# A change to a kernel

A Trainium2 kernel in Tile. Each change is traced through the code before it is run; then its result is given, and at the end why.

## The inputs

From the reference program:

~~~python
D_MODEL = 1024
BATCH = 1
SEQ = 512
DEPTH = 2
GRID_W = 64
CTX_LEN = 256
EPS = 1e-6
NEG = -1e30
Q_BLOCK = 128
ROPE_DIM = 64
ROPE_THETA = 10000.0
A_HEADS = 8
A_KV_HEADS = 2
A_HEAD_DIM = ROPE_DIM
A_WINDOW = 128
B_HEADS = 4
B_HEAD_DIM = ROPE_DIM
C_HEADS = 4
C_Q_RANK = 256
C_KV_RANK = 128
C_NOPE_DIM = 128
C_ROPE_DIM = ROPE_DIM
C_V_DIM = 128
D_HEADS = 8
D_HEAD_DIM = 64
D_WIN_ROWS = 8
D_WIN_COLS = 16
MIX_EVEN = A_HEADS * A_HEAD_DIM + B_HEADS * 2 * B_HEAD_DIM
MIX_ODD = C_HEADS * C_V_DIM + D_HEADS * D_HEAD_DIM
EVEN_SPLITS = (A_HEADS * A_HEAD_DIM, A_KV_HEADS * A_HEAD_DIM, A_KV_HEADS * A_HEAD_DIM, B_HEADS * 2 * B_HEAD_DIM, B_HEADS * 2 * B_HEAD_DIM, B_HEADS * 2 * B_HEAD_DIM, MIX_EVEN)
ODD_SPLITS = (C_Q_RANK, C_KV_RANK, C_ROPE_DIM, D_HEADS * D_HEAD_DIM, D_HEADS * D_HEAD_DIM, D_HEADS * D_HEAD_DIM, MIX_ODD)
IN_EVEN = sum(EVEN_SPLITS)
IN_ODD = sum(ODD_SPLITS)
HEAD_DIM = 64
LRU_WIDTH = 512
LRU_BLOCKS = 8
LRU_BLOCK = LRU_WIDTH // LRU_BLOCKS
def setup_inputs(seed=0):
    out = dict(first_inputs(seed))
    for name, value in second_inputs(seed + 1).items():
        if name != "x":
            out[name + "_2"] = value
    return out
def setup_inputs(seed=0):
    import zlib
    import numpy as np
    out = dict(_drawn_inputs(seed))
    spreads = {}
    factors = {'ev_norm_g': 6.452,
     'ev_b_ada': 2.707,
     'ev_a_sink': 8.0,
     'ev_b_lambda': 8.0,
     'ev_b_subln_g': 7.434,
     'od_norm_g': 8.0,
     'od_b_ada': 4.064,
     'od_c_q_norm_g': 8.0,
     'od_c_kv_norm_g': 8.0,
     'od_d_rpb': 8.0,
     'l0_norm_mix_2': 3.319,
     'l0_norm_ffn_2': 4.245,
     'l0_mod_b_2': 3.597,
     'l0_conv_b_2': 8.0,
     'l0_lru_ba_2': 8.0,
     'l0_lru_bx_2': 8.0,
     'l0_cmp_pe_k_2': 8.0,
     'l0_cmp_w1_k_2': 4.308,
     'l0_cmp_w2_k_2': 4.307,
     'l1_norm_mix_2': 5.349,
     'l1_norm_ffn_2': 4.345,
     'l1_mod_b_2': 5.687}
    for name, (base, spread) in spreads.items():
        noise = np.random.default_rng([zlib.crc32(name.encode()), seed]).standard_normal(out[name].shape)
        drawn = base * np.exp(spread * noise) if base else spread * noise
        out[name] = jnp.asarray(drawn.astype(out[name].dtype))
    for name, factor in factors.items():
        out[name] = (out[name] * factor).astype(out[name].dtype)
    return out
~~~

## The kernel

This version passes the check below. Parts that the changes do not touch are left out, as marked.

~~~python
import math
from contextlib import ExitStack
import numpy as np
import concourse.bass as bass
import concourse.tile as tile
from concourse import mybir
from concourse._compat import with_exitstack
F32 = mybir.dt.float32
F32R = mybir.dt.float32r
I32 = mybir.dt.int32
AF = mybir.ActivationFunctionType
ALU = mybir.AluOpType
AX = mybir.AxisListType
PSUM = bass.MemoryType.PSUM
P = 128
D = 1024
KT = D // P
S = 512
L = 256
NB = S // P
NEG = -1e30
# ... lines 22 to 38 left out
class Net:
    def __init__(self, ctx, tc, d, out):
        self.ctx, self.tc, self.nc, self.d, self.out = ctx, tc, tc.nc, d, out
        self.flip = 0
        self.fq, self.due, self.pend = [], 0.0, None
        self.pw = 772
        pool = lambda name, bufs, **kw: ctx.enter_context(tc.tile_pool(name=name, bufs=bufs, reuse_waits="tile", **kw))
# ... lines 46 to 51 left out
        self.psS = pool("psS", 2, space=PSUM)
        self.psT = pool("psT", 2, space=PSUM)
        self.psM = pool("psM", 2, space=PSUM)
    def mark(self, name, tiles):
        pass
    def slot(self):
        return self.xp.tile([P, S], F32, tag="x", name="x")
    def S(self):
        return self.psS.tile([P, 1024], F32, tag="S", name="psS")
    def raw(self):
        return self.wp.tile([P, 1024], F32, tag="raw", name="raw", bufs=4)
    def T(self):
        return self.psT.tile([P, 512], F32, tag="T", name="psT")
    def M(self):
        return self.psM.tile([P, 512], F32, tag="M", name="psM")
# ... lines 67 to 71 left out
    def copy(self, out, in_):
        self.flip ^= 1
        if self.flip:
            self.nc.scalar.activation(out, in_, AF.Copy)
        else:
            self.nc.vector.tensor_copy(out, in_)
# ... lines 78 to 86 left out
        raw = self.raw()
# ... lines 88 to 92 left out
    def mm3(self, out, lhs, rhs, start, stop):
        mm = self.nc.tensor.matmul
        (lh, ll), (rh, rl) = lhs, rhs
        mm(out, lhsT=lh, rhs=rh, start=start, stop=False)
        mm(out, lhsT=lh, rhs=rl, start=False, stop=False)
        mm(out, lhsT=ll, rhs=rh, start=False, stop=stop)
    def proj(self, outs, w, hs, m=P, nk=KT, k0=0, total=KT):
        H, Lo = w
        for k in range(nk):
            lhs = (H[:, k * m:(k + 1) * m], Lo[:, k * m:(k + 1) * m])
            for o, h in zip(outs, hs):
# ... lines 104 to 118 left out
    def bcast_rows(self, out, y, n):
        for b in range(n):
            self.nc.tensor.matmul(out[:, b * P:(b + 1) * P], lhsT=y[:, b:b + 1].to_broadcast([P, P]), rhs=self.ident,
                                  start=True, stop=True)
    def sumsq(self, acc, k, x, c0):
# ... lines 124 to 128 left out
        else:
            sq = self.slot()[:, :n]
            nc.scalar.activation(sq, x, AF.Square)
            nc.vector.tensor_add(a, a, sq)
    def colsum(self, acc):
        nb = acc.shape[-1] // P
        ss = self.T()[:, :nb]
# ... lines 136 to 147 left out
    def scaled(self, xs, bc, s, sh, out, c0, perm=False):
# ... lines 149 to 151 left out
        for k in range(KT):
            t = self.slot()[:, :n]
# ... lines 154 to 167 left out
    def out_proj(self, wload, parts, last, update, done, total=KT):
# ... lines 169 to 176 left out
        whole, split = parts
        for m in range(KT - last):
            chunk(m, whole)
        for p in split:
            for m in range(KT - last, KT):
                chunk(m, [p])
            done(p[0])
    def silu_cols(self, name, cols):
        nc = self.nc
        st = self.cp.tile([P, KT, 32], F32, tag=name, name=name)
        nc.gpsimd.memset(st, 0.0)
        for i, c in enumerate(cols):
            th = self.sp.tile([P, 8], F32, tag="th", name="th")
            nc.scalar.activation(th, self.vec(c), AF.Tanh, scale=0.5)
            nc.vector.scalar_tensor_tensor(th, th, 1.0, self.vec(c), op0=ALU.add, op1=ALU.mult)
            nc.vector.tensor_scalar(st[:, :, i], th, 0.5, None, op0=ALU.mult)
        return st
    def gemv(self, pre, chunks):
        nc = self.nc
        first = pre in ("ev", "od")
        W = self.d[pre + ("_w_ada" if first else "_mod_w")]
        st, ncond, dst = (self.st1, 2, self.mods[pre]) if first else (self.st2, 1, self.mods[pre])
        bias = self.vec(pre + ("_b_ada" if first else "_b"))
        def item(m):
            raw = self.raw()
            nc.sync.dma_start(out=raw, in_=W[m])
            ps = self.M()[:, :P]
            for k in range(KT):
                j = k % 4
                nc.tensor.matmul(ps[32 * j:32 * j + 32, :], lhsT=st[:, k, :], rhs=raw[:, k * P:(k + 1) * P],
                                 start=(k < 4), stop=(k >= 4))
            self.gtail()
            i = m % 4
            if not i:
                self.gsb = self.gp.tile([P, 4 * P], F32, tag="gsb", name="gsb")
            self.copy(self.gsb[:, i * P:(i + 1) * P], ps)
            if i == 3:
                self.gpend = lambda sb=self.gsb: tail(m - 3, sb)
        def tail(m, sb):
            tr = self.T()
            for i in range(4):
                nc.tensor.transpose(tr[:, i * P:(i + 1) * P], sb[:, i * P:(i + 1) * P], self.ident)
            v = tr.rearrange("p (c j r) -> p c r j", c=4, j=4)[:, :, 0:ncond, :]
            o = dst[:, m:m + 4, :]
            nc.vector.tensor_reduce(out=o, in_=v, op=ALU.add, axis=AX.X)
            nc.vector.tensor_add(o, o, bias[:, m:m + 4].unsqueeze(2).to_broadcast([P, 4, ncond]))
        return [(0.55, lambda m=m: item(m)) for m in chunks]
    def gtail(self):
        if self.gpend is not None:
            self.gpend()
            self.gpend = None
    def queue(self, *work):
        self.fq += work
    def load(self):
        return sum(c for c, _ in self.fq)
    def fill(self, budget):
        self.due += budget
        while self.fq and self.due > 0:
            self.pop()
    def pop(self):
        c, f = self.fq.pop(0)
        f()
        self.due -= c
# ... lines 240 to 245 stand in the diff
        self.gtail()
        self.due = 0.0
    def step(self, second):
        if self.pend is not None:
            self.pend()
        self.pend = second
    @staticmethod
    def mix(a, b):
        out, n = [], 0
        for i, x in enumerate(a):
            out.append(x)
            m = (i + 1) * len(b) // len(a)
            out += b[n:m]
            n = m
        return out + b[n:]
    def scale_cols(self, name, g, mod, c0, cond):
        s = self.cp.tile([P, KT], F32, tag=name, name=name)
        self.nc.vector.scalar_tensor_tensor(s, mod[:, c0:c0 + KT, cond], 1.0, g, op0=ALU.add, op1=ALU.mult)
        return s
    def rope(self, t, ps, c0, perm):
        nc = self.nc
        m, n = t.shape
        r = self.slot()[:m, :n]
        nc.vector.stream_shuffle(r, ps, mask=ROT)
        if perm:
            v = lambda a: a.rearrange("p (c r) -> p c r", r=8)
            w = lambda a: a.rearrange("p (r c) -> p c r", r=8)[:, c0 // 8:(c0 + n) // 8]
        else:
            v, w = lambda a: a, lambda a: a[:, c0:c0 + n]
        nc.vector.tensor_mul(v(t), v(ps), w(self.cos[:m]))
        nc.gpsimd.tensor_mul(v(r), v(r), w(self.sin[:m]))
        nc.vector.tensor_add(t, t, r)
    def stack(self, st, t, c0, scale):
        n = t.shape[-1]
        for i in range(2):
            a, b = slice(64 * i, 64 * i + 64), slice(64 - 64 * i, 128 - 64 * i)
            h, l = st[i][a, c0:c0 + n], st[i][b, c0:c0 + n]
            self.split(t[a], h, l, scale)
    def stacks(self, pool, n):
        return [pool.tile([P, n], F32R, tag="qst", name="qst") for _ in range(2)]
    def dups(self, pool, n, heads=2):
        return [[pool.tile([P, n], F32R, tag="kdup", name="kdup") for _ in range(2)] for _ in range(heads)]
    def dup(self, kd, t, c0):
        n = t.shape[-1]
        for i, (h, l) in enumerate(kd):
            a = slice(64 * i, 64 * i + 64)
            self.split(t[a], h[a, c0:c0 + n], l[a, c0:c0 + n])
    def spread(self, kd):
        for i, hl in enumerate(kd):
            a, b = slice(64 * i, 64 * i + 64), slice(64 - 64 * i, 128 - 64 * i)
            for t in hl:
                self.nc.gpsimd.dma_start(out=t[b], in_=t[a])
    def scores(self, out, q, k, c0, c1):
        mm = self.nc.tensor.matmul
        mm(out, lhsT=q, rhs=k[0][:, c0:c1], start=True, stop=False)
        mm(out, lhsT=q, rhs=k[1][:, c0:c1], start=False, stop=True)
    def soft_masked(self, ps, mask, w, l, init, sink=None):
        nc = self.nc
        p = self.ap.tile([P, self.pw], F32, tag="P", name="P")
        m = self.sp.tile([P, 1], F32, tag="m", name="m", bufs=8)
        e = w
        if sink is not None:
# ... lines 308 to 313 left out
    def soft(self, ps, w, l):
        nc = self.nc
        p = self.ap.tile([P, self.pw], F32, tag="P", name="P")
        m = self.sp.tile([P, 1], F32, tag="m", name="m", bufs=8)
# ... lines 318 to 320 left out
    def pv(self, items):
        nc = self.nc
        for g in range(0, len(items), 4):
            grp = items[g:g + 4]
            n = len(grp) * P
            tr = self.T()
            for i, it in enumerate(grp):
                nc.tensor.transpose(tr[:, i * P:(i + 1) * P], it[0], self.ident)
            pt = self.slot()
            self.copy(pt[:, :n], tr[:, :n])
            for i, it in enumerate(grp):
                nc.tensor.matmul(it[2], lhsT=it[1], rhs=pt[:, i * P:(i + 1) * P], start=it[3], stop=it[4])
# ... lines 333 to 336 left out
    def cut(hs, c0, n):
        return [(h[:, c0:c0 + n], l[:, c0:c0 + n]) for h, l in hs]
    def parts(self, wap, groups, sink, m=P):
        st = {}
        def part(i):
            if not i:
                st["w"] = self.loadw(wap)
            h, c0 = groups[i]
            ps = self.M()[:m, :h[0][0].shape[-1]]
            self.proj([ps], st["w"], [h], m=m)
            sink(c0, ps)
        return [(0.01015 * h[0][0].shape[-1], lambda i=i: part(i)) for i, (h, _) in enumerate(groups)]
    def tok_v(self, outs, wname, hs, res):
        st = {}
        def part(half, tb):
# ... lines 352 to 354 left out
            h, c0 = hs[tb]
# ... lines 356 to 363 left out
            self.copy(outs[tb][:, half * 256:half * 256 + 256], ps)
# ... lines 365 to 367 left out
    def setup(self):
# ... lines 369 to 371 left out
        self.ident = cp.tile([P, P], F32, tag="ident", name="ident")
        nc.sync.dma_start(out=self.ident, in_=d["ident"])
# ... lines 374 to 381 left out
    def even(self):
        nc, d, tc = self.nc, self.d, self.tc
        self.x_es = self.ctx.enter_context(ExitStack())
        with ExitStack() as es:
            pool = lambda name, bufs: es.enter_context(tc.tile_pool(name=name, bufs=bufs, reuse_waits="tile"))
# ... lines 387 to 389 left out
            self.xp = self.y_es.enter_context(tc.tile_pool(name="tmp", bufs=6, reuse_waits="tile"))
            self.yp = self.y_es.enter_context(tc.tile_pool(name="y32", bufs=8, reuse_waits="tile"))
# ... lines 392 to 397 left out
            acc, cacc = self.slot(), self.slot()
# ... lines 399 to 425 left out
            self.xp = self.x_es.enter_context(tc.tile_pool(name="x", bufs=13, side="right", reuse_waits="tile"))
            self.cx_es = ExitStack()
            cxp = self.cx_es.enter_context(tc.tile_pool(name="cx", bufs=8, reuse_waits="tile"))
            acc, cacc = self.slot(), cxp.tile([P, L], F32, tag="cacc", name="cacc", bufs=1)
# ... lines 430 to 436 left out
            def update(m, key, ps):
                if key == "x":
                    x = self.x[m] = self.slot()
# ... lines 440 to 459 left out
    def even_attn(self, hx, hc, mod):
# ... lines 461 to 463 left out
        hs = [(hx, 0), (hc, S)]
        hs_tok = [(hx, tb * P) for tb in range(NB)] + [(hc, tb * P) for tb in range(L // P)]
        with ExitStack() as es:
            pool = lambda name, bufs, e=es: e.enter_context(tc.tile_pool(name=name, bufs=bufs, reuse_waits="tile"))
            self.ap = pool("attn", 5)
            tpool = pool("evt", 2)
# ... lines 470 to 476 left out
            def roped(c0, ps):
                if c0 >= S:
                    return ps
                t = tpool.tile([P, S], F32, tag="t", name="t")
                self.rope(t, ps, c0, False)
                return t
            def q_parts(key, wap):
                def sink(c0, ps):
                    if not c0:
                        R[key, "st"] = self.stacks(qp, S + L)
                    self.stack(R[key, "st"], roped(c0, ps), c0, 0.125)
                return self.parts(wap, hs, sink)
            def k_parts(key, wap, kp):
# ... lines 490 to 495 left out
                return self.parts(wap, hs, sink)
            def g_parts(key, wap):
# ... lines 498 to 503 left out
                return self.parts(wap, hs, sink)
# ... lines 505 to 514 left out
            def v_sink(c0, ps):
                n = ps.shape[-1]
                t = tpool.tile([P, S], F32, tag="t", name="t")[:, :n]
                nc.scalar.activation(t, ps, AF.Copy)
                tr = self.T()
                for c in range(n // P):
                    nc.tensor.transpose(tr[:, c * P:(c + 1) * P], t[:, c * P:(c + 1) * P], self.ident)
                self.copy(va[:, c0 // P:(c0 + n) // P, :], tr[:, :n])
            self.queue(*k_parts("A", wi[0], kpA), *self.parts(wi[1], hs, v_sink))
            for j in range(2):
                self.queue(*q_parts(("A", j), wi[2 + 2 * j]), *g_parts(("A", j), wi[3 + 2 * j]))
            self.need(R, ("A", 0))
            def a_first(j, n):
                if n < NB:
                    lo, hi = max(0, n - 1) * P, min(NB, n + 2) * P
# ... lines 530 to 535 left out
                for i in range(2):
# ... lines 537 to 542 left out
                    if n >= NB:
# ... lines 544 to 567 left out
            for j in range(4):
                self.need(R, ("A", j))
                if 0 < j < 3:
                    self.queue(*q_parts(("A", j + 1), wi[4 + 2 * j]), *g_parts(("A", j + 1), wi[5 + 2 * j]))
                if j == 3:
                    self.queue(*q_parts(("B", 0), wi[10]), *g_parts(("B", 0), wi[12]))
# ... lines 574 to 576 left out
                for n in range(NB + 2):
# ... lines 578 to 584 left out
            def b_parts(h):
                return (q_parts(("B", h), wi[10 + 3 * h]) + k_parts(("B", h), wi[11 + 3 * h], kpB)
# ... lines 587 to 602 left out
            def b_first(h, n):
                kn = 6 if n < NB else 2
# ... lines 605 to 608 left out
                for i in range(2):
                    q = R[("B", h), "st"][i][:, n * P:(n + 1) * P]
                    sc = self.S()
                    if n < NB:
# ... lines 613 to 618 left out
            def b_second(h, n, y, sq, kn, w, ls, pr):
# ... lines 620 to 631 left out
                if n == NB + 1:
                    bc = self.rstd_rows(sq, 1.0 / P)
                    nc.vector.tensor_mul(y, y, bc)
            for h in range(4):
# ... lines 636 to 640 left out
                for n in range(NB + 2):
# ... lines 642 to 649 left out
    def soft_sink(self, ps, w, l, nsink):
        nc = self.nc
        p = self.ap.tile([P, self.pw], F32, tag="P", name="P")
        m = self.sp.tile([P, 1], F32, tag="m", name="m", bufs=8)
        e = self.sp.tile([P, 1], F32, tag="e", name="e", bufs=8)
# ... lines 655 to 660 left out
    def odd(self):
        nc, d, tc, c1 = self.nc, self.d, self.tc, self.c1
        with ExitStack() as es:
            pool = lambda name, bufs, e=es: e.enter_context(tc.tile_pool(name=name, bufs=bufs, reuse_waits="tile"))
# ... lines 665 to 670 left out
            tpool = pool("odt", 2, esM)
# ... lines 672 to 675 left out
            hs = [(hx, 0), (hc, S)]
# ... lines 677 to 679 left out
            def g_parts(j, wap):
# ... lines 681 to 684 left out
                return self.parts(wap, hs[:1], sink)
            mp = pool("mla", 1, esM)
            mp2 = pool("mla2", 2, esM)
            def small_norm(srcs, gains, n, dim, tag):
                acc = self.ap.tile([P, self.pw], F32, tag="P", name="P")[:, :n]
                nc.scalar.activation(acc, srcs[0], AF.Square)
                for t in srcs[1:]:
                    sq = self.slot()
# ... lines 693 to 703 left out
            ckv = self.ap.tile([P, self.pw], F32, tag="P", name="P")[:, :S + L]
# ... lines 705 to 708 left out
            def cq_sink(i):
                def sink(_, ps):
                    R["cq", i] = self.slot()
# ... lines 712 to 716 left out
            def kr_sink(c0, ps):
                if not c0:
                    t = tpool.tile([P, S], F32, tag="t", name="t")[:64]
# ... lines 720 to 725 left out
            def vm_part(tb):
# ... lines 727 to 732 left out
                self.copy(vm[tb], ps)
            qscale = 192.0 ** -0.5
            def qp_part(h):
# ... lines 736 to 739 left out
                t = tpool.tile([P, S], F32, tag="t", name="t")
# ... lines 741 to 761 left out
            pk, pr = self.parts(wi[0], hs[:1], ckv_sink), self.parts(d["od_w_kr"], hs[:1], kr_sink, m=64)
            self.queue(*pk, *pr, *self.parts(wi[1], hs[:1], cq_sink(0)), *self.parts(wi[2], hs[:1], cq_sink(1)),
                       *self.parts(wi[0], hs[1:], ckv_sink), *self.parts(d["od_w_kr"], hs[1:], kr_sink, m=64))
            self.queue(*[(0.65, lambda tb=tb: vm_part(tb)) for tb in range(6)], *m_parts(0))
            self.need(R, 0)
            def m_first(h, n):
# ... lines 768 to 771 left out
                mm = nc.tensor.matmul
                for c0, c1_ in ((0, S), (S, S + L)):
                    o = sc[:, c0:c1_]
                    mm(o, lhsT=qh[:, sl], rhs=knh[:, c0:c1_], start=True, stop=False)
                    mm(o, lhsT=qh[:, sl], rhs=knl[:, c0:c1_], start=False, stop=False)
                    mm(o, lhsT=ql[:, sl], rhs=knh[:, c0:c1_], start=False, stop=False)
                    mm(o, lhsT=qpe[:, sl], rhs=krd[0][0][:, c0:c1_], start=False, stop=False)
                    mm(o, lhsT=qpe[:, sl], rhs=krd[0][1][:, c0:c1_], start=False, stop=True)
# ... lines 780 to 789 left out
            for h in range(4):
# ... lines 791 to 793 left out
                for n in range(NB):
# ... lines 795 to 810 left out
            def q_parts(j, wap):
                def sink(_, ps):
                    R["q", j] = self.stacks(qp, S)
                    self.stack(R["q", j], ps, 0, 0.125)
                return self.parts(wap, hs[:1], sink)
            def k_parts(j, wap):
# ... lines 817 to 822 left out
                return self.parts(wap, hs, sink)
# ... lines 824 to 834 left out
            def d_parts(j):
                return ([(0.0, lambda: bias_part(j))] + q_parts(j, wi[7 + 3 * j]) + k_parts(j, wi[8 + 3 * j])
                        + g_parts(4 + j, wi[9 + 3 * j]))
            def d_first(j, n):
                lo, hi = max(0, n - 1) * P, min(NB, n + 2) * P
# ... lines 840 to 871 left out
            self.queue(*self.tok_v(vd, "od_w_vd", [(hx, tb * P) for tb in range(NB)] + [(hc, tb * P) for tb in range(L // P)],
                                   R), *d_parts(0))
            for j in range(4):
# ... lines 875 to 877 left out
                for n in range(NB):
# ... lines 879 to 889 left out
            self.cp = self.x_es.enter_context(tc.tile_pool(name="const2", bufs=1, side="right", reuse_waits="tile"))
# ... lines 891 to 900 left out
            def update(m, key, ps):
# ... lines 902 to 907 left out
                sq = self.slot()[:, :n]
# ... lines 909 to 937 left out
    def ffn(self, pre, h, gate, done):
        nc, d, tc = self.nc, self.d, self.tc
        NF = 22
        with ExitStack() as es:
            fp = es.enter_context(tc.tile_pool(name=pre + "ffn", bufs=1, reuse_waits="tile"))
            pieces = [[fp.tile([P, S], F32R, tag=f"p{i}", name=f"p{i}", bufs=NF) for i in range(2)] for _ in range(NF)]
            def hidden(f, c0, n):
                hs = [self.cut(h, c0, n)]
                pg = self.M()[:, :n]
                self.proj([pg], self.loadw(d[pre + "_wg"][f]), hs)
                sg = self.slot()[:, :n]
                nc.scalar.activation(sg, pg, AF.Silu)
                pu = self.S()[:, :n]
                self.proj([pu], self.loadw(d[pre + "_wu"][f]), hs)
# ... lines 952 to 970 left out
    def norm_to(self, s, sh):
        hs = []
        def done(acc, c0, n):
            if not c0:
                hs.extend(self.htiles(S))
            self.norm_part(self.x, acc, c0, n, s, sh, hs)
        return hs, done
# ... lines 978 to 983 left out
    def layer0(self):
# ... lines 985 to 990 left out
        with ExitStack() as es:
            pool = lambda name, bufs: es.enter_context(tc.tile_pool(name=name, bufs=bufs, reuse_waits="tile"))
# ... lines 993 to 995 left out
            tpool = pool("t0", 2)
# ... lines 997 to 1000 left out
            hs = [(h, 0)]
# ... lines 1002 to 1006 left out
            cmk = cp.tile([P, NB, 31], F32, tag="cmk", name="cmk")
            nc.sync.dma_start(out=cmk, in_=d["mask_cmp"])
# ... lines 1009 to 1026 left out
                w1 = [self.raw() for _ in range(2)]
                pz = self.M()[:, :62].rearrange("p (g i) -> p g i", g=2)
                for u in range(2):
                    nc.sync.dma_start(out=w1[u], in_=d["w1_" + nm][u])
                    t = R["c" + nm][u].rearrange("p (g c) -> p g c", g=2)
                    for j in range(8):
                        nc.tensor.matmul(pz, lhsT=w1[u][:, j * P:(j + 1) * P],
                                         rhs=t[:, :, 8 * u + j:8 * u + j + 8 * 30 + 1:8],
                                         start=(u + j == 0), stop=(u + j == 8))
                z = cp.tile([P, 62], F32, tag="z" + nm, name="z" + nm)
                nc.scalar.activation(z.rearrange("p (g i) -> p g i", g=2), pz, AF.Copy)
                R["g" + nm] = cp.tile([P, 62], F32, tag="gz" + nm, name="gz" + nm)
                self.gelu2(R["g" + nm], z, 62)
            def cmp_out(nm):
                gz = R["g" + nm]
                if nm == "k":
                    ps = self.M()[:, :62]
                    nc.tensor.matmul(ps, lhsT=w2k, rhs=gz, start=True, stop=True)
                    kc = cp.tile([P, 2, 32], F32, tag="kc", name="kc")
                    nc.gpsimd.memset(kc[:, :, 31:32], 0.0)
                    nc.vector.tensor_copy(kc[:, :, 0:31], ps.rearrange("p (g i) -> p g i", g=2))
                    R["kc"] = [cp.tile([P, 2, 32], F32R, tag=f"kc{i}", name=f"kc{i}") for i in range(2)]
                    self.split(kc, R["kc"][0], R["kc"][1], 0.5)
                else:
                    ps = self.M()[:31, :128]
                    for g in range(2):
                        nc.tensor.matmul(ps[:, 64 * g:64 * g + 64], lhsT=gz[:, 31 * g:31 * g + 31], rhs=w2v,
                                         start=True, stop=True)
                    R["vc"] = cp.tile([31, 2, 64], F32, tag="vcm", name="vcm")
                    nc.vector.tensor_scalar(R["vc"], ps.rearrange("p (g e) -> p g e", g=2), 0.5, None, op0=ALU.mult)
            def k_sink(nm):
                def sink(c0, ps):
                    if not c0:
                        R["k" + nm] = self.dups(kp, S)
                    self.dup(R["k" + nm], ps, c0)
                    if c0 + ps.shape[-1] == S:
                        self.spread(R["k" + nm])
                return sink
            def v_sink(nm):
                def sink(_, ps):
                    R["v" + nm] = self.tok_major(cp, tpool, ps, "v" + nm)
                return sink
            def gate_sink(_, ps):
                tg = tpool.tile([P, S], F32, tag="t", name="t")[:24]
                nc.scalar.activation(tg, ps, AF.Tanh, scale=0.5)
                tr = self.T()
                for n in range(NB):
                    nc.tensor.transpose(tr[:, n * 24:n * 24 + 24], tg[:, n * P:(n + 1) * P], self.ident[:24, :24])
                R["gt"] = cp.tile([P, NB, 8, 3], F32, tag="gts", name="gts")
                nc.vector.tensor_scalar(R["gt"].rearrange("p n h c -> p (n h c)"), tr[:, :96], 1.0, 0.5,
                                        op0=ALU.add, op1=ALU.mult)
            def q_parts(j):
                def sink(_, ps):
                    R["q", j] = self.stacks(qp, S)
                    self.stack(R["q", j], ps, 0, 0.125)
                return self.parts(wi[6 + j], hs, sink)
            gv = self.gemv("l1", range(48))
            lru = self.lru_parts(hs, wi, pool, ys)
            for c0 in (0, 256):
                hh = [(self.cut(h, c0, 256), c0)]
                self.queue(*self.parts(wi[2], hh, k_sink("s")), *self.parts(wi[3], hh, k_sink("w")),
                           *self.parts(wi[0], hh, cmp_sink("k")), *self.parts(wi[1], hh, cmp_sink("v")))
            self.queue((1.7, lambda: cmp_hidden("k")), (1.7, lambda: cmp_hidden("v")),
                       *self.parts(wi[4], hs, v_sink("s")), (0.2, lambda: cmp_out("k")),
                       *self.parts(wi[5], hs, v_sink("w")), (0.2, lambda: cmp_out("v")),
                       *self.parts(d["l0_w_gts"], hs, gate_sink, m=24), *q_parts(0), (1.2, lambda: self.nsa_cmp(0, R, cmk, tpool)),
                       *lru[0:1], (0.9, lambda: self.nsa_cmp2(0, R, tpool)))
            for j in range(4):
                self.need(R, j)
                nxt = lru[1:3] if not j else lru[3 * j:3 * j + 3]
                if j < 3:
                    nxt = nxt[:-2] + [*q_parts(j + 1), (1.2, lambda j=j: self.nsa_cmp(j + 1, R, cmk, tpool)), nxt[-2],
                                      (0.9, lambda j=j: self.nsa_cmp2(j + 1, R, tpool)), nxt[-1]]
                self.queue(*self.mix(nxt, gv[12 * j:12 * j + 12]))
                self.nsa_pair(j, R, ys[4 + j])
            self.step(None)
            self.drain()
            self.mark("l0_y", [a for a, _ in ys])
            hf, done = self.norm_to(sf, shf)
            self.res_out(lambda m: [(self.loadw(d["l0_w_out"][m]), KT)], ys, gm, 4, done)
        self.mark("l0_mix", self.x)
        self.l1mods = self.second_mods("l1")
        self.h, done = self.norm_to(*self.l1mods[:2])
        self.ffn("l0", hf, gf, done)
        self.mark("l0", self.x)
    def tok_major(self, pool, tpool, ps, tag):
        nc = self.nc
        t = tpool.tile([P, S], F32, tag="t", name="t")
        nc.scalar.activation(t, ps, AF.Copy)
        tr = self.T()
        for c in range(NB):
            nc.tensor.transpose(tr[:, c * P:(c + 1) * P], t[:, c * P:(c + 1) * P], self.ident)
        v = pool.tile([P, NB, P], F32, tag=tag, name=tag)
        nc.vector.tensor_copy(v.rearrange("p c e -> p (c e)"), tr)
        return v
    def gelu2(self, out, z, n):
        nc = self.nc
        t = self.slot()[:, :n]
        nc.scalar.activation(t, z, AF.Square)
        nc.vector.tensor_scalar(t, t, GELU_C * 0.044715, GELU_C, op0=ALU.mult, op1=ALU.add)
        nc.vector.tensor_mul(t, t, z)
        nc.scalar.activation(t, t, AF.Tanh)
        nc.vector.scalar_tensor_tensor(out, t, 1.0, z, op0=ALU.add, op1=ALU.mult)
    def lru_parts(self, hs, wi, pool, ys):
        nc, d = self.nc, self.d
        lp = pool("lru", 1)
        lam = self.vec("lam")
        s = [self.sp.tile([P, 4], F32, tag=f"sp{i}", name=f"sp{i}") for i in range(2)]
        nc.scalar.activation(s[0], lam, AF.Abs)
        nc.scalar.activation(s[0], s[0], AF.Exp, scale=-1.0)
        nc.scalar.activation(s[0], s[0], AF.Ln, bias=self.ones, scale=1.0)
        nc.vector.tensor_scalar(s[1], lam, -1.0, 0.0, op0=ALU.mult, op1=ALU.max)
        sp4, nsp4 = (lp.tile([P, 4], F32, tag=f"sp4{i}", name=f"sp4{i}") for i in range(2))
        nc.vector.tensor_add(s[1], s[1], s[0])
        nc.vector.tensor_scalar(sp4, s[1], 4.0, None, op0=ALU.mult)
        nc.vector.tensor_scalar(nsp4, s[1], -4.0, None, op0=ALU.mult)
        hb = lp.tile([P, 8], F32, tag="hb", name="hb")
        nc.vector.tensor_scalar(hb[:, 0:4], self.vec("ba"), 0.5, None, op0=ALU.mult)
        nc.vector.tensor_scalar(hb[:, 4:8], self.vec("bx"), 0.5, None, op0=ALU.mult)
        cw = self.vec("conv_w").rearrange("p (k c) -> p k c", k=4)
        wg = lp.tile([P, 8, P], F32, tag="wg", name="wg")
        nc.sync.dma_start(out=wg, in_=d["lru_w"])
        st = {}
        def conv(c, ps):
            ax = lp.tile([P, S + 3], F32, tag="ax", name="ax")
            nc.gpsimd.memset(ax[:, 0:3], 0.0)
            nc.scalar.activation(ax[:, 3:], ps, AF.Copy)
            xc = lp.tile([P, S], F32, tag="xc", name="xc")
            nc.vector.tensor_scalar(xc, ax[:, 0:S], cw[:, 0, c:c + 1], self.vec("conv_b")[:, c:c + 1],
                                    op0=ALU.mult, op1=ALU.add)
            for k in range(1, 4):
                nc.vector.scalar_tensor_tensor(xc, ax[:, k:k + S], cw[:, k, c:c + 1], xc, op0=ALU.mult, op1=ALU.add)
            st[c] = ax, xc
        def recur(c):
            ax, xc = st[c]
            th = []
            for i in range(2):
                pg = self.M()
                nc.tensor.matmul(pg, lhsT=wg[:, 4 * i + c, :], rhs=xc, start=True, stop=True)
                t = lp.tile([P, S], F32, tag=f"th{i}", name=f"th{i}")
                nc.scalar.activation(t, pg, AF.Tanh, scale=0.5, bias=hb[:, 4 * i + c:4 * i + c + 1])
                th.append(t)
            t, u = th
            a = lp.tile([P, S], F32, tag="a", name="a")
            nc.scalar.activation(a, t, AF.Exp, scale=nsp4[:, c:c + 1], bias=nsp4[:, c:c + 1])
            nc.scalar.activation(t, t, AF.Tanh, scale=sp4[:, c:c + 1], bias=sp4[:, c:c + 1])
            a2 = self.slot()
            nc.vector.tensor_mul(a2, a, a)
            nc.vector.scalar_tensor_tensor(t, a2, 1.0, t, op0=ALU.add, op1=ALU.mult)
            nc.scalar.activation(t, t, AF.Sqrt, scale=0.25)
            nc.gpsimd.memset(t[:, 0:1], 0.5)
            nc.vector.scalar_tensor_tensor(u, u, 1.0, xc, op0=ALU.add, op1=ALU.mult)
            nc.vector.tensor_mul(u, u, t)
            nc.vector.tensor_tensor_scan(t, a, u, 0.0, op0=ALU.mult, op1=ALU.add)
            st[c] = ax, t
        def close(c, ps):
            ax, hs_ = st[c]
            g2 = ax[:, :S]
            self.gelu2(g2, ps, S)
            nc.vector.scalar_tensor_tensor(g2, g2, 0.5, hs_, op0=ALU.mult, op1=ALU.mult)
            self.split(g2, ys[c][0], ys[c][1])
        out = []
        for c in range(4):
            out += self.parts(wi[10 + 2 * c], hs, lambda _, ps, c=c: conv(c, ps))
            out.append((1.7, lambda c=c: recur(c)))
            out += self.parts(wi[11 + 2 * c], hs, lambda _, ps, c=c: close(c, ps))
        return out
    def nsa_cmp(self, j, R, cmk, tpool):
        nc = self.nc
        g = j // 2
        qs, (kch, kcl) = R["q", j], R["kc"]
        mm = nc.tensor.matmul
        ps = self.M()[:, :NB * 2 * 32].rearrange("p (n i c) -> p n i c", n=NB, i=2)
        for n in range(NB):
            for i in range(2):
                q = qs[i][:, n * P:(n + 1) * P]
                mm(ps[:, n, i, :], lhsT=q, rhs=kch[:, g, :], start=True, stop=False)
                mm(ps[:, n, i, :], lhsT=q, rhs=kcl[:, g, :], start=False, stop=True)
        pc = tpool.tile([P, NB, 2, 31], F32, tag="pc", name="pc")
        mx = self.sp.tile([P, NB, 2], F32, tag="cmx", name="cmx")
        for i in range(2):
            nc.vector.tensor_add(pc[:, :, i, :], ps[:, :, i, 0:31], cmk)
        nc.vector.tensor_reduce(out=mx, in_=pc, op=ALU.max, axis=AX.X)
        nc.vector.tensor_scalar(mx, mx, -BIG, None, op0=ALU.max)
        bc = lambda a: a.unsqueeze(3).to_broadcast([P, NB, 2, 31])
        nc.vector.tensor_sub(pc, pc, bc(mx))
        nc.scalar.activation(pc, pc, AF.Exp)
        lc = self.sp.tile([P, NB, 2], F32, tag="clc", name="clc")
        nc.vector.tensor_reduce(out=lc, in_=pc, op=ALU.add, axis=AX.X)
        nc.vector.tensor_scalar(lc, lc, 1e-30, None, op0=ALU.max)
        nc.vector.reciprocal(lc, lc)
        nc.vector.tensor_mul(lc, lc, R["gt"][:, :, 2 * j:2 * j + 2, 0])
        nc.vector.tensor_mul(pc, pc, bc(lc))
        R["pc", j] = pc
    def nsa_cmp2(self, j, R, tpool):
        ptc = tpool.tile([P, NB, 2, P], F32, tag="ptc", name="ptc", bufs=1)[:31]
        for n0 in (0, 2):
            tr = self.T()[:31]
            for n in (n0, n0 + 1):
                for i in range(2):
                    o = ((n - n0) * 2 + i) * P
                    self.nc.tensor.transpose(tr[:, o:o + P], R["pc", j][:, n, i, :], self.ident)
            self.copy(ptc[:, n0:n0 + 2].rearrange("p n i q -> p (n i q)"), tr)
        R["ptc", j] = ptc
        R[j] = True
    def nsa_pair(self, j, R, y):
        nc = self.nc
        g = j // 2
        qs, vcm, gts, ptc = R["q", j], R["vc"], R["gt"], R["ptc", j]
        kds, vts = {b: R["k" + b] for b in "sw"}, {b: R["v" + b] for b in "sw"}
        mm = nc.tensor.matmul
        def first(n):
            w = (n + 1) * P
            ls = self.sp.tile([P, 2, 2], F32, tag="l4", name="l4")
            pr = []
            for i in range(2):
                q = qs[i][:, n * P:(n + 1) * P]
                sc = self.S()
                row = []
                for b, nm in enumerate("sw"):
                    s_ = sc[:, b * 512:b * 512 + w]
                    self.scores(s_, q, kds[nm][g], 0, w)
                    row.append(self.soft_masked(s_, self.caus[:, 512 - w:], w, ls[:, i, b:b + 1], self.big))
                pr.append(row)
            return w, ls, pr
        def second(n, w, ls, pr):
            rs = self.sp.tile([P, 2, 2], F32, tag="r4", name="r4")
            nc.vector.reciprocal(rs, ls)
            nc.vector.tensor_mul(rs, rs, gts[:, n, 2 * j:2 * j + 2, 1:3])
            O = self.O()[:, :P]
            items = [[], []]
            for i in range(2):
                o = O[64 * i:64 * i + 64, :]
                mm(o, lhsT=vcm[:, g, :], rhs=ptc[:, n, i, :], start=True, stop=False)
                for b, nm in enumerate("sw"):
                    p = pr[i][b]
                    nc.vector.tensor_scalar(p[:, :w], p[:, :w], rs[:, i, b:b + 1], None, op0=ALU.mult)
                    for c in range(n + 1):
                        items[i].append((p[:, c * P:(c + 1) * P], vts[nm][:, c, g * 64:g * 64 + 64], o, False,
                                         b == 1 and c == n))
            self.pv([it for z in zip(*items) for it in z])
            sl = slice(n * P, (n + 1) * P)
            self.split(O, y[0][:, sl], y[1][:, sl])
        per = self.load() / NB
        for n in range(NB):
            a = first(n)
            self.fill(per)
            self.step(lambda n=n, a=a: second(n, *a))
    def layer1(self):
        nc, d, tc = self.nc, self.d, self.tc
        sm, shm, gm, sf, shf, gf = self.l1mods
        h = self.h
        with ExitStack() as es:
            pool = lambda name, bufs: es.enter_context(tc.tile_pool(name=name, bufs=bufs, reuse_waits="tile"))
            yp = pool("y1", 1)
            self.ap = pool("attn1", 6)
            cp = pool("c1", 1)
            tpool = pool("t1", 2)
            kp = pool("kp1", 6)
            qp = pool("qp1", 16)
            ys = [[yp.tile([P, S], F32R, tag=f"y{j}{i}", name=f"y{j}{i}") for i in range(2)] for j in range(KT)]
            wi = d["l1_w_in"]
            hs = [(h, 0)]
            R = {}
            wx = cp.tile([P, NB, 8], F32, tag="wx", name="wx")
            def ki_sink(c0, ps):
                n = ps.shape[-1]
                if not c0:
                    R["ki"] = self.dups(kp, S, heads=1)
                self.dup(R["ki"], ps, c0)
                wt = tpool.tile([P, S], F32, tag="t", name="t")[64:72, :n]
                nc.scalar.activation(wt, ps[64:72], AF.Copy, scale=8.0 ** -0.5)
                tr = self.T()[:, :n // 16]
                for b in range(n // P):
                    nc.tensor.transpose(tr[:, b * 8:b * 8 + 8], wt[:, b * P:(b + 1) * P], self.ident[64:72, 64:72])
                nc.vector.tensor_copy(wx[:, c0 // P:(c0 + n) // P, :].rearrange("p n h -> p (n h)"), tr)
                if c0 + n == S:
                    self.spread(R["ki"])
            idx = {n: cp.tile([P, (n + 1) * P], F32, tag=f"idx{n}", name=f"idx{n}") for n in range(1, NB)}
            def qi_sink(j):
                def sink(c0, ps):
                    if not c0:
                        R["qi", j] = self.stacks(qp, S)
                    self.stack(R["qi", j], ps, c0, 1.0)
                return sink
            def idx_part(j):
                for i in range(2):
                    hd = 2 * j + i
                    for n in range(1, NB):
                        w = (n + 1) * P
                        s_ = self.S()[:, :w]
                        self.scores(s_, R["qi", j][i][:, n * P:(n + 1) * P], R["ki"][0], 0, w)
                        rl = tpool.tile([P, S], F32, tag="rl", name="rl", bufs=3)[:, :w]
                        nc.scalar.activation(rl, s_, AF.Relu, scale=0.125)
                        prev = self.caus[:, 512 - w:] if hd == 0 else idx[n]
                        nc.vector.scalar_tensor_tensor(idx[n], rl, wx[:, n, hd:hd + 1], prev, op0=ALU.mult, op1=ALU.add)
            masks = {0: self.caus[:, 384:], 1: idx[1], 2: idx[2], 3: idx[3]}
            def select(n):
                for r in range(16):
# ... lines 1326 to 1333 left out
            def v_sink(_, ps):
                R["v"] = self.tok_major(cp, tpool, ps, "vt")
            def q_parts(j):
                def sink(_, ps):
                    R["q", j] = self.stacks(qp, S)
                    self.stack(R["q", j], ps, 0, 0.125)
                    R[j] = True
                return self.parts(wi[6 + j], hs, sink)
            for c0 in (0, 256):
                hh = [(self.cut(h, c0, 256), c0)]
                self.queue(*self.parts(d["l1_w_ki"], hh, ki_sink, m=72), *self.parts(wi[0], hh, qi_sink(0)),
                           *self.parts(wi[1], hh, qi_sink(1)), *self.parts(wi[2], hh, qi_sink(2)))
            self.queue((2.0, lambda: idx_part(0)), *self.parts(wi[3], hs, qi_sink(3)),
                       (2.0, lambda: idx_part(1)), (2.0, lambda: idx_part(2)))
            self.queue(*self.parts(wi[4], hs, k_sink), (2.0, lambda: idx_part(3)), *self.parts(wi[5], hs, v_sink))
            self.queue(*q_parts(0), *q_parts(1))
# ... lines 1350 to 1374 left out
            for j in range(2, 8):
                self.queue(*q_parts(j))
            for n in range(NB):
                if n < NB - 1:
# ... lines 1379 to 1391 left out
        def done(acc, c0, n):
            sl = slice(c0, c0 + n)
            bc = self.rstd_rows(acc[:, sl], 1.0 / D)
            for m in range(KT):
                t = self.slot()[:, :n]
# ... lines 1397 to 1407 left out
    K, M = w.shape
# ... lines 1409 to 1414 left out
def _layout(i):
# ... lines 1416 to 1418 left out
    col = lambda v: np.asarray(v).reshape(-1, P).T
# ... lines 1420 to 1431 left out
    o["ident"] = np.eye(P, dtype=np.float32)
    o["x"] = i["x"][0].T.reshape(KT, P, S)
    o["ctx"] = i["ctx"][0].T.reshape(KT, P, L)
# ... lines 1435 to 1438 left out
    parts = [ka, va]
    for j in range(4):
        parts += [blk(qa, j), blk(g, j)]
    for j in range(4):
        parts += [blk(qb, j), blk(kb, j), blk(g, 4 + j)]
    o["ev_w_in"] = _chunks(cat(parts, axis=1))
# ... lines 1445 to 1450 left out
    ang = cat([ar, ar, ac, ac], axis=1).T
# ... lines 1452 to 1457 left out
    nxt = np.where(b <= a, 0, NEG).astype(np.float32)
    o["mask_mid"] = cat([z, z, prev, z, nxt], axis=1)
    o["mask_first"] = cat([z, z, z, nxt], axis=1)
    o["mask_causal"] = cat([z, z, z, nxt], axis=1)
# ... lines 1462 to 1464 left out
    parts = [ckv, cq] + [blk(g, j) for j in range(4)]
    for j in range(4):
        parts += [blk(qd, j), blk(kd, j), blk(g, 4 + j)]
    o["od_w_in"] = _chunks(cat(parts, axis=1))
# ... lines 1469 to 1495 left out
    ag, ax, q, kc, vc, ks, vs, kw, vw, gts = np.split(w, np.cumsum([512, 512, 512] + [128] * 6).tolist(), axis=1)
    parts = [kc, vc, ks, kw, vs, vw, q]
    for j in range(4):
        parts += [blk(ax, j), blk(ag, j)]
    o["l0_w_in"] = _chunks(cat(parts, axis=1))
    o["l0_w_gts"] = _flat(gts)
    for nm in "kv":
        o["pe_" + nm] = i[f"l0_cmp_pe_{nm}_2"].reshape(16, P).T
# ... lines 1504 to 1512 left out
    tq = np.arange(S).reshape(NB, P).T[:, :, None]
# ... lines 1514 to 1519 left out
def kernel(**inputs):
# ... lines 1521 to 1531 left out
    return np.ascontiguousarray(y.reshape(D, S).T)[None]
~~~

## The check

Each version is built for the chip and then run in the instruction-level simulator with its race detector on. The run must end, and the outputs must be finite and agree with the reference within bounds. A version can fail by a data race, a semaphore race, a deadlock, NaN or inf, wrong values, a read of memory that it has not written, or a refusal by the build. The simulator fills memory that was never written with NaN and refuses most reads of bytes that still belong to an earlier tile. Tile gives a tile its slot at its first write; tiles of one tag take their slots in the order in which the code first writes them, while other ready work may be reordered; a deadlock over slots is found when the kernel is built.

## Change 1, to the kernel above

~~~diff
--- before.py
+++ after.py
@@ -240,6 +240,7 @@
     def need(self, res, key):
         while key not in res:
             self.pop()
+        self.due = 0.0
     def drain(self):
         while self.fq:
             self.pop()
~~~

### Trace

1. The diff has one hunk. `need` gains `self.due = 0.0` after its pop loop. It touches no operand, shape or semaphore directly. It changes how many queued items later `fill` calls emit, and so where in code order the first writes of queued work stand, among them those in `M`, `T`, `t`, `pc`, `ptc`, `qst`, `gsb`.

2. What did `due` hold before? `pop` does `self.due -= c` for each item, so `need` left a debt that `fill` had to repay. `layer0` enters after a `drain`, or otherwise with a small balance. Its first queue costs 8 parts of 0.01015*256 = 2.6 (20.8), plus 3.4, two parts of 5.2, 0.4, the gate part 5.2, `q_parts(0)` 5.2, 1.2, `lru[0:1]` 5.2 and 0.9, about 52.5. `R[0]` is set by `nsa_cmp2(0)`, the last item, so `need(R, 0)` pops it all and `due` is near -52. Pair 0 adds only about 20.8 over four fills, so no fill emitted anything. `need(R, 1)` emitted `nsa_cmp2(1)` after `second(2)` of pair 0, with only `second(3)` pending.

3. What happens now in pair 0? `nxt` is `[q_parts(1) 5.197, cmp 1.2, recur 1.7, cmp2 0.9, close 5.197]`, mixed with 12 gemv items of 0.55. `mix` gives q, g, g, cmp, g, g, recur, g, g, g, cmp2, g, g, close, g, g, g. The total is 20.794, so `per` is 5.198, starting from `due` 0.
   - n=0: q brings the spent total to 5.197, and one g to 5.747.
   - n=1, budget 10.397: g, cmp, g, g, recur, g bring it to 10.847.
   - n=2, budget 15.595: g, g, cmp2 (12.847), g, g, close (19.144).
   - n=3: the last three g.

   The emitted order is thus `first(2)`, `nsa_cmp2(1)`, `second(1)`, `first(3)`, `second(2)`, then pair 1's `first(0)` and its fill, then `second(3)` of pair 0 through `self.pend`.

4. Can `nsa_cmp2(1)` finish where it now stands? It allocates `ptc` with `bufs=1`. Its first write is `self.copy(ptc[:, n0:n0 + 2]...)`, which must wait until pair 0's `ptc` is released. That tile is still read by `mm(o, lhsT=vcm[:, g, :], rhs=ptc[:, n, i, :], ...)` in `second(1)`, `second(2)` and `second(3)`, all later in the code. The two transposed groups `tr = self.T()[:31]` each wait for such a copy. `T` comes from `psT` with 2 buffers, so both slots stay held.

5. Could the later matmuls be reordered ahead? The ptc matmuls need no `T`, only `O`. The body of `O` is among the left-out lines 67 to 71. The banks settle the limit: `S` is 1024 fp32, two banks, times 2 = 4; `T` is 2; `M` is 2. The Trainium skill's PSUM page gives 8 banks of 2 KiB per partition, so these pools fill it, and `O` must share one of these two-slot tags.

6. Take `O` on `M` or `S`. `second(1)` writes its ptc matmuls into O(1), but its `pv` calls `self.T()` and must wait for a slot held by cmp2. O(1) stays live, since the rest of its accumulation is in `pv` and `self.split(O, ...)` comes after `pv`. `second(2)` may take the other slot, O(2), and its `pv` stops behind the same `T`. O(3) then needs a third slot and waits on O(1). The cycle is: O(3) waits on O(1), on `pv(1)`, on a `T` slot, on the copy into the new `ptc`, on release of the old `ptc`, on `second(3)`'s matmul into O(3). If `O` is on `T`, O(1) itself waits behind the two cmp2 tiles and the cycle is shorter.

7. Was this cycle absent before? Then only `second(3)` followed cmp2. Its single `O` could get a slot, its ptc matmuls ran ahead of its `pv`, and the old `ptc` was freed. That ordering closes, so the passing version agrees with this count.

8. Among other users of `need`, the `("A", j)` and odd phases also emit queued parts earlier. Their deciding pool sizes (such as `qp`) are mostly left out, so nothing is concluded there. The change adds no unwritten read, as `need` still pops until the key exists.

9. Ranking: the slot cycle through `ptc`, `T` and `O` in layer 0, pair 0 follows from the printed counts and holds under any reordering that keeps tag order. It should be found when the kernel is built, before any value exists. The forecast is a deadlock.

Verdict before the run: it deadlocks (chance of passing: 5 in 100).

### Result

The version deadlocked.

~~~text
DeadlockException: Deadlock detected!
Tile ptc_11418 (needed by I-11424, InstActivation from kernel.py::75) is waiting for a slot of tag 'ptc' (without tag= or offset=, a tile's tag is its name) of pool 't0' (bufs=1); all of that tag's slots are held by ptc_11121.
Tile psT_11454 (needed by I-11455, InstMatmult from kernel.py::218) is waiting for a slot of tag 'T' of pool 'psT' (bufs=2); all of that tag's slots are held by psT_11419, psT_11425.
Tile P_11390 (needed by I-11392, InstCustomDveAnt from kernel.py::311) is waiting for a slot of tag 'P' (without tag= or offset=, a tile's tag is its name) of pool 'attn0' (bufs=7); all of that tag's slots are held by P_11215, P_11221, P_11228, P_11234, P_11371, P_11377, P_11384.
Tile psS_11551 (needed by I-11552, InstMatmult from kernel.py::301) is waiting for a slot of tag 'S' of pool 'psS' (bufs=2); all of that tag's slots are held by psS_11381, psS_11538.
Tile gsb_11461 (needed by I-11462, InstTensorCopy from kernel.py::77) is waiting for a slot of tag 'gsb' (without tag= or offset=, a tile's tag is its name) of pool 'gsb' (bufs=1); all of that tag's slots are held by gsb_11342.
Tile raw_11731 (needed by I-11732, InstDMACopy from kernel.py::202) is waiting for a slot of tag 'raw' (without tag= or offset=, a tile's tag is its name) of pool 'w' (bufs=4); all of that tag's slots are held by raw_11564, raw_11576, raw_11588, raw_11711.
Tile psM_11566 (needed by I-11567, InstMatmult from kernel.py::206) is waiting for a slot of tag 'M' of pool 'psM' (bufs=2); all of that tag's slots are held by psM_11445, psM_11506.
Tile ax_12316 (needed by I-12317, InstMemset from kernel.py::1153) is waiting for a slot of tag 'ax' (without tag= or offset=, a tile's tag is its name) of pool 'lru' (bufs=1); all of that tag's slots are held by ax_11703.
If the tiles on a line above must be live at the same time, raise bufs= for their tag or give some of them another tag.
  line 1529, in kernel: with _tile.TileContext(nc) as tc:
~~~

## Trying a fix

Steps 4 to 6 found it: ptc_11418 waits for ptc_11121, while psT_11419 and psT_11425 hold both T slots. With bufs=1, cmp2 must follow the prior pair's last reader. Leaving the budgeted queue supplies that order for every pair without more SBUF; only reordering within fills would not.

~~~diff
--- before.py
+++ after.py
@@ -1094,9 +1094,11 @@
                        *lru[0:1], (0.9, lambda: self.nsa_cmp2(0, R, tpool)))
             for j in range(4):
-                self.need(R, j)
+                self.need(R, ("pc", j) if j else 0)
+                if j:
+                    self.step(None)
+                    self.nsa_cmp2(j, R, tpool)
                 nxt = lru[1:3] if not j else lru[3 * j:3 * j + 3]
                 if j < 3:
-                    nxt = nxt[:-2] + [*q_parts(j + 1), (1.2, lambda j=j: self.nsa_cmp(j + 1, R, cmk, tpool)), nxt[-2],
-                                      (0.9, lambda j=j: self.nsa_cmp2(j + 1, R, tpool)), nxt[-1]]
+                    nxt = nxt[:-2] + [*q_parts(j + 1), (1.2, lambda j=j: self.nsa_cmp(j + 1, R, cmk, tpool)), *nxt[-2:]]
                 self.queue(*self.mix(nxt, gv[12 * j:12 * j + 12]))
                 self.nsa_pair(j, R, ys[4 + j])
~~~

For pairs 1 to 3, `step(None)` emits the previous `second(3)` before `nsa_cmp2(j)`, so every reader of the old ptc precedes the new write. The T copies then finish, and later gemv tails can obtain T. The `due` reset stays, and no pool grows. The key `("pc", j)` guarantees `nsa_cmp` has run. The remaining risk is a second slot cycle in layer 1, whose calls of `need` are likely among left-out lines. A pass is expected. Chance of passing: 82 in 100.

The patched version passed the check.

The run confirms that the patched version builds and agrees with the reference; it was not run on a chip. The patch cures the fault and keeps the reset. "must follow the prior pair's last reader" is false: the first kernel passed with `second(3)` pending. "Leaving the budgeted queue" by itself only puts `nsa_cmp2(j)` back behind `second(2)` of the prior pair, where it stood before the change; the flush adds the order after `second(3)`. The flush also places `second(3)` before the next pair's `first(0)`, which is more order than the first kernel needed. The patch was not run without the flush. The layer 1 risk was a guess at left-out lines.

## Why change 1 failed

The deciding rule is in the message and in the check's text: a tile whose tag has no free slot waits for a holder's release, and tiles of one tag are first written in code order. A holder whose readers stand behind that wait is never released.

Before the change, the debt kept `nsa_cmp2(1)` back until `need(R, 1)`, when only one `second` of pair 0 was pending.

On a chip. The build stops while the instructions are being ordered, so no program exists and nothing reaches a chip.

The trace in hindsight. The forecast was right. Step 3 decided it: its running totals recount correctly and place `nsa_cmp2(1)` ahead of three readers of the old `ptc`; step 4 then found the held `T` slots.

Step 6 is false in "`second(2)` may take the other slot, O(2)". The two `M` slots are held by `psM_11445`, a gemv product waiting for `gsb_11461`, and `psM_11506`, likely O(1). The gemv tile `psM_11566` comes next in that tag, so O(2) gets none. The gemv tail `psT_11454`, which closes this link, was left out of the cycle.

Steps 5 to 7 rested on the left-out body of `O`. The message makes tag `M` likely, which narrows that doubt. The terms in step 2 add up to about 52.7, not 52.5, which does not alter its conclusion. The `need` calls doubted in step 8 are not named, and the patched version passed with the reset still in all of them.

To carry over. When a change to a work-queue budget moves a queued producer earlier, check whether it writes a tile whose tag has every slot held, by holders that still have readers later in code order (with `bufs=1` one such holder is enough), and whether it meanwhile holds slots those readers, or work queued ahead of them, need.
